# A change to a kernel

A Trainium2 kernel in raw Bass. Each change is traced through the code before it is run; then its result is given, and at the end why.

## The inputs

From the reference program:

~~~python
D_MODEL = 2048
BATCH = 1
SEQ = 256
DEPTH = 2
N_A_LAYERS = DEPTH // 2
N_B_LAYERS = DEPTH - N_A_LAYERS
SSM_WIDTH = D_MODEL // 2
SSM_GROUP = 16
SSM_GROUPS = SSM_WIDTH // SSM_GROUP
SSM_STATE = 64
DT_MIN = 0.001
DT_MAX = 0.1
N_HEADS = 16
HEAD_DIM = 128
N_KV_HEADS = 4
HEADS_PER_KV = N_HEADS // N_KV_HEADS
ATTN_WIDTH = N_HEADS * HEAD_DIM
KV_WIDTH = N_KV_HEADS * HEAD_DIM
N_BRANCH = 3
CMP_BLOCK = 32
CMP_STRIDE = 16
SEL_BLOCK = 64
N_SELECT = 16
WINDOW = 512
Q_BLOCK = 64
B_IN_WIDTH = ATTN_WIDTH * (1 + N_BRANCH) + N_BRANCH * N_HEADS
LN_EPS = 1e-5
DEEPNORM_ALPHA = (2 * DEPTH) ** 0.25
DEEPNORM_BETA = (8 * DEPTH) ** -0.25
MASK_VALUE = -1e30
FORCE_SCORE = 1e6
DEPTH_2 = 1
EPS = 1e-6
CHUNK = 64
A_HEADS = 8
A_DK = 128
A_DV = 128
A_WIDTH = A_HEADS * A_DV
B_QK_HEADS = 4
B_V_HEADS = 8
B_DK = 128
B_DV = 128
B_WIDTH = B_V_HEADS * B_DV
CONV = 4
B_CONV_CH = 2 * B_QK_HEADS * B_DK + B_WIDTH
MIX_WIDTH = A_WIDTH + B_WIDTH
P_HEADS = 8
N_KEYS = 128
P_DKEY = 256
def setup_inputs(seed=0):
    out = dict(first_inputs(seed))
    for name, value in second_inputs(seed + 1).items():
        if name != "x":
            out[name + "_2"] = value
    return out
def setup_inputs(seed=0):
    import zlib
    import numpy as np
    out = dict(_drawn_inputs(seed))
    spreads = {}
    factors = {'a_lam_re': 64.0,
     'a_lam_im': 29.016,
     'a_log_dt': 31.488,
     'a_b_re': 34.808,
     'a_b_im': 36.864,
     'a_c_re': 34.184,
     'a_c_im': 34.304,
     'a_b_glu': 61.037,
     'cmp_pos_k': 64.0,
     'cmp_pos_v': 8.0,
     'hgrn_norm_g_2': 57.886,
     'gdn_norm_g_2': 58.392,
     'final_norm_g_2': 24.596,
     'ffn_norm_g_2': 19.873}
    for name, (base, spread) in spreads.items():
        noise = np.random.default_rng([zlib.crc32(name.encode()), seed]).standard_normal(out[name].shape)
        drawn = base * np.exp(spread * noise) if base else spread * noise
        out[name] = jnp.asarray(drawn.astype(out[name].dtype))
    for name, factor in factors.items():
        out[name] = (out[name] * factor).astype(out[name].dtype)
    return out
~~~

## The kernel

This version passes the check below. Parts that the changes do not touch are left out, as marked.

~~~python
import itertools
from contextlib import ExitStack
import numpy as np
import concourse.bass as bass
from concourse import mybir
F32 = mybir.dt.float32
F32R = mybir.dt.float32r
BF16 = mybir.dt.bfloat16
U32 = mybir.dt.uint32
ALU = mybir.AluOpType
ACT = mybir.ActivationFunctionType
AX = mybir.AxisListType
P = 128
T = 256
TT = T // P
D = 2048
KC = D // P
# ... lines 18 to 21 left out
BANKS = 3
BANK = 512
E = D // 2
# ... lines 25 to 28 left out
NCMP, CSTRIDE, CBLOCK = (T - 32) // 16 + 1, 16, 32
SCALE = float(HD) ** -0.5
# ... lines 31 to 37 left out
BVH, BQH = 8, 4
# ... lines 39 to 43 left out
AT_KV = AT_A_OUT + N_A_OUT
# ... lines 45 to 48 left out
AT_WQ = AT_OUT2 + N_OUT2
AT_EXPERTS = AT_WQ + N_WQ
# ... lines 51 to 53 left out
SEGMENTS = (((AT_B_IN + 8, "weights", 0),)
            + tuple((AT_B_IN + 9 + n, "weights", 8 * (n % 3) + n // 3 - n) for n in range(24))
            + ((AT_IN2, "weights", 0),)
            + tuple((AT_IN2 + end, "weights", at - first) for first, end, at in IN2_TURNS)
# ... lines 58 to 76 left out
class Steps:
    def __init__(self, eng, own):
        self.eng, self.own, self.n = eng, own, {}
    def __call__(self, ins, sem=None):
        sem = self.own if sem is None else sem
        key = id(sem)
        self.n[key] = self.n.get(key, 0) + 1
        ins.then_inc(sem, 1)
        self.eng.wait_ge(sem, self.n[key])
class Kernel:
    def __init__(self, nc, ctx, ins, out):
        self.nc, self.ctx, self.ins, self.out, self.part = nc, ctx, ins, out, []
        self.mem = ctx.enter_context(nc.sbuf_tensor("mem", [P, MEM], F32))
        self.rounded = ctx.enter_context(nc.sbuf_tensor("rounded", [P, ROUNDED], F32R))
        self.ps = ctx.enter_context(nc.psum_tensor("ps", [P, 8, BANK], F32))
        self.landed = [self.sem(f"piece_landed_{s}") for s in range(RAW)]
        self.high_done = self.sem("high_done")
        self.low_done = self.sem("low_done")
        self.multiplied = self.sem("multiplied")
        self.bank_free = self.sem("bank_free")
        self.issued = 0
        self.vstep, self.astep, self.gstep = self.sem("vector_step"), self.sem("scalar_step"), self.sem("pool_step")
        self.steps = {}
        self.ident = self.at(-WORK0, P)
        self.iota = self.at(P - WORK0, P)
        self.spare = self.at(2 * P - WORK0, 8)
        self.part = []
# ... lines 104 to 107 left out
    def new_part(self):
# ... lines 109 to 111 left out
        for s in self.steps.values():
            s.n = {id(s.own): s.n.get(id(s.own), 0)}
    def at(self, off, n):
        assert WORK0 + off + n <= MEM, (off, n)
        return self.mem[:, WORK0 + off:WORK0 + off + n]
    def split_x(self, low, at=0, n=KC * T):
        return self.rounded[:, X_HIGH + at:X_HIGH + at + n], self.at(low, n // 2).bitcast(BF16)
    def split_small(self, low, n, at=0):
# ... lines 120 to 131 left out
    def stream(self, sp, upto, ahead=RAW):
        upto = min(PIECES * upto + ahead, PIECES * AT_EXPERTS + RAW)
        while self.issued < upto:
# ... lines 135 to 138 left out
            src = self.ins[name]
            groups = (end - i) // RAW
            if i >= RAW and groups >= 2:
                with sp.Fori(0, groups) as g:
                    for j in range(RAW):
                        sp.wait_ge(self.low_done, g * RAW + (i + j - RAW + 1))
                        sp.dma_start(self.raw((i + j) % RAW),
                                     src[bass.ds(g * RAW + (i + j + shift), 1)].rearrange("a p n -> (a p) n")
                                     ).then_inc(self.landed[(i + j) % RAW], 16)
                self.issued += groups * RAW
            else:
                if i >= RAW:
                    sp.wait_ge(self.low_done, i - RAW + 1)
                sp.dma_start(self.raw(i % RAW), src[i + shift]).then_inc(self.landed[i % RAW], 16)
# ... lines 153 to 162 left out
    def tiles(self, eng, n, body, loop=True):
        groups = n // BANKS if loop else 0
        done = 0
        if groups >= 2:
            with eng.Fori(0, groups) as g:
                for j in range(BANKS):
                    body(g * BANKS + j, j, g)
            done = groups * BANKS
# ... lines 171 to 187 left out
    def piece(self, pe, c, act, kind):
        t, part = divmod(c, PIECES)
        if part == 0:
            pe.wait_ge(self.bank_free, t + 1)
        pe.wait_ge(self.low_done, c + 1)
        self.piece_products(c, part, t % BANKS, act, kind).then_inc(self.multiplied, 1)
    def multiply(self, pe, first, n, act, kind, ready=None):
        def body(t, j, g):
            bank = (first + j) % BANKS
            pe.wait_ge(self.bank_free, g * BANKS + (first + j + 1))
            for part in range(PIECES):
                c = PIECES * (first + j) + part
                if ready is not None:
                    pe.wait_ge(ready, part + 1)
                pe.wait_ge(self.low_done, g * PIECES * BANKS + (c + 1))
                self.piece_products(c, part, bank, act, kind).then_inc(self.multiplied, 1)
        self.tiles(pe, n, body)
    def split_and_drain(self, eng, first, n, split, emit=None):
        def pieces(c, g):
            for part in range(PIECES):
                split(eng, PIECES * (first + c) + part, g, PIECES * BANKS)
        def drain(t, j, g):
            if emit:
                eng.wait_ge(self.multiplied, g * PIECES * BANKS + PIECES * (first + j + 1))
                emit((first + j) % BANKS, t).then_inc(self.bank_free, 1)
        def body(t, j, g):
            pieces(j + 1, g)
            drain(t, j, g)
# ... lines 216 to 228 stand in the diff
        return a.rearrange("p (c t n) -> p c t n", t=TT, n=P)[:, 4 * c:4 * c + 4, tt, :]
    def bank(self, b, tile):
        return self.ps[:, (tile % BANKS + b) % 8, :].rearrange("p (c n) -> p c n", n=P)
    def copy_turned(self, act, dst, full, high, tile):
        for b in range(8):
            act.wait_ge(full, b + 1)
            self.nc.scalar.copy(self.turned_bank(dst[0], b), self.bank(b, tile)).then_inc(high, 1)
    def low_turned(self, dve, dst, b, high, low, tile):
        dve.wait_ge(high, b + 1)
        self.nc.vector.tensor_tensor(self.turned_bank(dst[1], b), self.bank(b, tile), self.turned_bank(dst[0], b).bitcast(F32),
                                     ALU.subtract).then_inc(low, 1)
    def norm_moments(self, v, st, n, moments, var):
        for tt in range(TT):
            v(self.nc.vector.bn_aggr(moments[:, 2 * tt:2 * tt + 2], st[:, n * tt:n * tt + n]))
        self.nc.vector.tensor_scalar(moments[:, 4:6], moments[:, 1:4:2], LN_EPS, None, ALU.add).then_inc(var, 1)
    def norm_centre(self, v, x, g, moments, tt):
        xs = x[:, tt * D:(tt + 1) * D]
        v(self.nc.vector.scalar_tensor_tensor(out=xs, in0=xs, scalar=moments[:, 2 * tt:2 * tt + 1], in1=g,
                                              op0=ALU.subtract, op1=ALU.mult))
    def norm_scale(self, v, x, out, b, moments, tt, signal):
        v(self.nc.vector.scalar_tensor_tensor(out=out[:, tt * D:(tt + 1) * D], in0=x[:, tt * D:(tt + 1) * D],
                                              scalar=moments[:, 8 + tt:9 + tt], in1=b, op0=ALU.mult, op1=ALU.add), signal)
    def rms_scale(self, v, x, out, root, g, tt, signal):
# ... lines 252 to 258 stand in the diff
    def pieces(self, j):
        at = PIECES * (self.first + j)
        return range(at + (0 if j else RAW), at + PIECES)
    def drained(self, j):
        return self.first + j + 1 + BANKS
    def fetch(self, sp, upto):
        for i, (to, name, layer) in enumerate(self.loads):
            self.k.stream(sp, self.first + 2 + 2 * i, ahead=0)
            src = self.k.ins[name]
            sp.dma_start(to, src if layer is None else src[layer]).then_inc(self.rows_in, 16)
        self.k.stream(sp, upto)
        sp.wait_ge(self.rows_in, 16 * len(self.loads))
    def part(self, pe, part, low, value):
        pe.wait_ge(low, value)
        self.k.piece(pe, PIECES * self.first + part, self.act, "token")
    def multiply(self, pe):
        self.k.multiply(pe, self.first + 1, self.n - 1, self.act, "token")
    def first_high(self, act):
        for c in range(RAW):
            self.k.high(act, PIECES * self.first + c)
    def first_low(self, dve):
        for c in range(RAW):
            self.k.low(dve, PIECES * self.first + c)
    def high(self, act):
        k, n = self.k, self.n
        a = k.stepper(act, k.astep)
        def squares(j):
            act.wait_ge(k.bank_free, self.drained(j))
            for tt in range(TT):
                at = tt * D + j * 256
                a(k.nc.scalar.activation(self.stats[:, 64:320], self.dst[:, at:at + 256], ACT.Square,
                                         accum_out=self.stats[:, n * tt + j:n * tt + j + 1]), self.squared)
        for j in range(n):
            for c in self.pieces(j):
                k.high(act, c)
            if self.scale == 1.0 and j >= 2:
                squares(j - 2)
        if self.scale == 1.0:
            squares(n - 2)
        k.nc.scalar.activation(k.spare[:, 4:6], k.spare[:, 0:2], ACT.Sqrt)
        if self.scale == 1.0:
            squares(n - 1)
    def low(self, dve):
        k, n = self.k, self.n
# ... lines 303 to 312 stand in the diff
                k.nc.vector.scalar_tensor_tensor(
                    out=rows(self.dst, j - 1), in0=rows(self.x, j - 1), scalar=self.scale,
                    in1=k.ps[:, t % BANKS, :].rearrange("p (a n) -> p a n", a=TT), op0=ALU.mult,
                    op1=ALU.add).then_inc(k.bank_free, 1)
                if self.scale != 1.0:
                    dve.wait_ge(k.bank_free, self.drained(j - 1))
                    for tt in range(TT):
# ... lines 320 to 325 stand in the diff
NG = T // STEP
S5_TMP, S5_M0, S5_UZ, S5_COS, S5_SIN, S5_PAR = 0, 2048, 4096, 8192, 10240, 12288
S5_B, S5_B2, S5_BT, S5_CT, S5_XLOW, S5_M1 = 13312, 15360, 17408, 25600, 35840, 35840
S5_GEL, S5_H0, S5_SMALL = 13312, 37888, 38912
LN_G, LN_B, LN_ST = 16384, 18432, 20480
S5_GLOW, S5_YLOW, S5_SZ = S5_BT + 4096, S5_BT + 5120, S5_BT + 6144
def s5_mixer(k):
    nc, ps, ins = k.nc, k.ps, k.ins
# ... lines 334 to 357 left out
    rows, dst = k.at(8192, 4096), k.at(12288, 4096)
    xs, z_done, g_high, g_low, sig_done, y_done, y_high, y_low = (k.sem(n) for n in (
        "x_rows z_silu g_high g_low sigmoids y_gated y_high y_low").split())
    rows_in, stats = k.sem("ln_rows"), k.at(LN_ST, 48)
# ... lines 362 to 382 left out
    S_BANK, Y_BANK = (4, 0), (4, 6)
# ... lines 384 to 387 left out
    with nc.Block() as block:
# ... lines 389 to 401 left out
        def _(act):
# ... lines 403 to 422 left out
            def make_dense(out, src, sem):
                for part in range(2):
                    for f in range(2):
                        ins = nc.scalar.copy(dense_of(out, part, f), own(src, part, f))
# ... lines 427 to 451 left out
            for t in range(N_A_IN):
# ... lines 453 to 458 left out
                dst, src = uz[:, t * BANK:(t + 1) * BANK], ps[:, t % BANKS, :]
                if t < N_A_IN // 2:
                    dst = dst.rearrange("p (b l n) -> p b l n", b=2, l=STEP)
                    src = src.rearrange("p (b n l) -> p b l n", b=2, l=STEP)
                nc.scalar.copy(dst, src).then_inc(k.bank_free, 1)
# ... lines 464 to 479 left out
            for h in range(2):
                for s in range(4):
                    rows = slice(32 * s, 32 * s + 32)
                    dst = mats[h].rearrange("p (n c) -> p n c", c=P)[rows, :, 32 * s:32 * s + 32]
                    src = ps[rows, 2 + h, :].rearrange("p (n c) -> p n c", c=32)
                    nc.scalar.copy(dst, src).then_inc(m_copied, 1)
            act.wait_ge(skip_in, 16)
            for j in range(ECH):
                last = nc.scalar.mul(skips[:, j * P:(j + 1) * P], k.ident, small[:, j:j + 1])
# ... lines 489 to 496 left out
            for h in range(2):
                act.wait_ge(y_sum, 2 * h + 2)
                for n in range(2):
                    j = 4 * h + 2 * n
                    dst = gel[:, j * T:(j + 2) * T].rearrange("p (b n l) -> p b l n", b=2, l=STEP)
                    src = ps[:, Y_BANK[h] + n, :].rearrange("p (b l n) -> p b l n", b=2, l=STEP)
                    nc.scalar.activation(dst, src, ACT.Gelu_apprx_tanh).then_inc(gelu_done, 1)
# ... lines 504 to 507 left out
            for n in range(N_GLU):
# ... lines 509 to 511 left out
                for sub in range(4):
                    j = 4 * n + sub
                    last = nc.scalar.activation(sig[:, j * T:(j + 1) * T],
                                                ps[:, t % BANKS + 3 * (sub // 2), (sub % 2) * T:(sub % 2) * T + T],
                                               ACT.Sigmoid, bias=small[:, 8 + j:9 + j])
                    last.then_inc(k.bank_free if sub == 3 else sig_done, 1)
                act.wait_ge(y_done, n + 1)
                nc.scalar.copy(half(yy_parts[0], n), half(yy, n)).then_inc(y_high, 1)
                act.dma_start(k.at((LN_G, LN_B)[n], 2048), ins[("ln_g", "ln_b")[n]][0]).then_inc(rows_in, 16)
# ... lines 521 to 523 left out
        def _(pe):
            def turn(l):
                src = (bb, b2)[min(l, 1)]
# ... lines 527 to 529 left out
                for n in range(4):
                    if l:
                        pe.wait_ge(b_copied, 4 * (l - 1) + n + 1)
                    for j in range(4):
                        at = n * BANK + j * P
                        mm = nc.tensor.transpose(ps[:, 4 + n, j * P:(j + 1) * P], src[:, at:at + P], k.ident)
# ... lines 536 to 584 left out
            def gated_pieces(first, n, parts, low, glu):
                for t in range(first, first + n):
                    pe.wait_ge(k.bank_free, t + 1)
                    for part in range(PIECES):
# ... lines 589 to 591 left out
                        for i, kk, sub in itertools.product(range(3), range(ECH // PIECES), range(4 if glu else 2)):
                            c = part * (ECH // PIECES) + kk
                            if glu:
                                out = ps[:, t % BANKS + 3 * (sub // 2), (sub % 2) * T:(sub % 2) * T + T]
# ... lines 596 to 612 left out
            pe.wait_ge(k.bank_free, AT_A_IN + 6 + BANKS)
            kernels()
            pe.wait_ge(k.bank_free, AT_A_IN + N_A_IN + BANKS)
# ... lines 616 to 630 left out
        def _(dve):
# ... lines 632 to 635 left out
            tt, ts_, stt = nc.vector.tensor_tensor, nc.vector.tensor_scalar, nc.vector.scalar_tensor_tensor
# ... lines 637 to 760 left out
            def unit(h, sp):
                u = 2 * h + sp
                table = lambda a: a[:, 512 * u:512 * u + 512]
                by = [table(k.at(o, 2048)).rearrange("p (s x) -> p s x", s=2).unsqueeze(1).to_broadcast([P, 2, 2, 256])
# ... lines 765 to 797 left out
            for h in range(2):
                dve.wait_ge(sig_done, 3 * h + 3)
                dve.wait_ge(k.bank_free, AT_GLU + h + 1 + BANKS)
# ... lines 801 to 805 left out
            for n in range(N_A_OUT):
# ... lines 807 to 810 left out
                for tt_ in range(TT):
# ... lines 812 to 816 left out
                    else:
                        last.then_inc(k.bank_free, 1)
                dve.wait_ge(k.bank_free, t + 1 + BANKS)
# ... lines 820 to 822 left out
            dve.wait_ge(rows_in, 32)
# ... lines 824 to 826 left out
ATT_SRC, GATE_LOW, ATT_OUT, OUTS = ATT + 1024, ATT + 4992, ATT + 3776, 7
N_ATT = N_KV + N_B_IN
# ... lines 829 to 836 left out
    for tt in range(TT):
# ... lines 838 to 843 left out
def attention(k):
    nc, ps = k.nc, k.ps
# ... lines 846 to 848 left out
    first, n_pieces = PIECES * AT_KV, PIECES * N_ATT
# ... lines 850 to 856 left out
    src = [k.at(ATT_SRC + CBLOCK * n_cmp * i, CBLOCK * n_cmp) for i in range(2)]
# ... lines 858 to 871 left out
    (masks, c_scores, c_raised, c_exp, c_norm, s_ready, m_ready, e_ready, turned, c_turned, pt_ready, ct_ready, o_ready,
     o_read, z_ready, y_ready, full, split) = (k.sem("att_" + n) for n in (
# ... lines 874 to 876 left out
    var, root, normed, h_full, h_high, h_low = (k.sem("ln1_" + n) for n in "var root rows turned high low".split())
    def drained(s):
        return AT_KV + s + 1 + BANKS
# ... lines 880 to 882 left out
        tt, h = STEPS[i]
# ... lines 884 to 887 left out
        at = (tile + g // 2) * BANK + kb * 256 + (g % 2) * HD
# ... lines 889 to 894 left out
    with nc.Block() as block:
# ... lines 896 to 905 left out
        def _(pe):
# ... lines 907 to 924 left out
            def turn(i):
# ... lines 926 to 931 left out
                nc.tensor.transpose(ps[0:NCMP, 6 + i % 2, 384:512], ce[:, tt * 240 + h * 15:tt * 240 + h * 15 + 15],
                                    k.ident).then_inc(c_turned, 1)
# ... lines 934 to 953 left out
            def turn_rows(b, j):
                for c in range(2):
                    for tt in range(TT):
                        to = (2 * j + c) * T + tt * P
                        mm = nc.tensor.transpose(ps[:, b, c * T + tt * P:c * T + tt * P + P], q[:, to:to + P], k.ident)
                mm.then_inc(full, 1)
# ... lines 960 to 984 left out
            for j in range(HEADS // 2):
                upto(AT_CSCORES + PIECES * j)
                pe.wait_ge(c_out, 2)
                pe.wait_ge(k.bank_free, drained(N_KV + j))
# ... lines 989 to 1025 left out
        def _(act):
            a = k.stepper(act, k.astep)
            at = [0]
            def drain(s):
                act.wait_ge(k.multiplied, first + PIECES * (s + 1))
# ... lines 1031 to 1035 left out
                nc.scalar.copy(k.at(to, BANK), ps[:, (AT_KV + s) % BANKS, :]).then_inc(k.bank_free, 1)
# ... lines 1037 to 1060 left out
            def scale(i):
# ... lines 1062 to 1070 left out
            def silu(m, b0, b1):
                act.wait_ge(k.bank_free, drained(N_KV + 8 + 3 * m + b1 - 1))
# ... lines 1073 to 1078 left out
            k.copy_turned(act, hT, h_full, h_high, AT_KV)
# ... lines 1080 to 1099 left out
            for p in range(AT_STEP[0], n_pieces + 1):
                upto(p)
                if p in (AT_STEP[0] + 1, AT_STEP[0] + 2):
                    tt = p - AT_STEP[0] - 1
                    act.wait_ge(c_raised, tt + 1)
                    nc.scalar.activation(ce[:, tt * 240:(tt + 1) * 240], ce[:, tt * 240:(tt + 1) * 240], ACT.Exp,
                                         scale=SCALE).then_inc(c_exp, 1)
# ... lines 1107 to 1110 left out
                if p - 8 in AT_STEP:
                    scale(AT_STEP.index(p - 8))
# ... lines 1113 to 1117 left out
            def y_high(j):
                act.wait_ge(full, j + 1)
                act.wait_ge(k.multiplied, first + n_pieces - 3 + j // 2)
# ... lines 1121 to 1130 left out
        def _(dve):
# ... lines 1132 to 1134 left out
            def upto(p):
                for n in range(at[0], min(p + LOW_AHEAD, n_pieces)):
                    k.low(dve, first + n)
                at[0] = max(at[0], min(p + LOW_AHEAD, n_pieces))
            def raise_source(i):
                dve.wait_ge(small_in, 64)
                dve.wait_ge(k.bank_free, drained(2 * i + 1))
                tiles = kv[:, 2 * i * BANK:(2 * i + 2) * BANK].rearrange("p (h t) -> p h t", t=T)
                places = src[i].rearrange("p (l h b) -> p l h b", l=CBLOCK, h=KVH)
# ... lines 1144 to 1202 left out
            k.norm_scale(v, pre, h1, b, moments, 0, normed)
            k.norm_centre(v, pre, g, moments, 1)
            k.norm_scale(v, pre, h1, b, moments, 1, normed)
# ... lines 1206 to 1264 left out
FFN_G, FFN_ST, FIN_SQ = 4096, 6144, 6656
H2, MIX = 0, 4096
AF, AQ, AI = 8192, 10240, 12288
PRB, QKV, TOK = 14336, 18432, 22528
CM, UM, TM, QM = 14336, 16384, 18432, 20480
NM, AM, QKT = 26624, 28672, 30720
MASKS, GDN_SMALL, BA, W_BETA, BETA_LOW = 32768, 34176, 34752, 34784, 35040
# ... lines 1272 to 1283 left out
def second_mixers(k):
    nc, ps = k.nc, k.ps
# ... lines 1286 to 1291 left out
    first, n_pieces = PIECES * AT_IN2, PIECES * N_IN2
    w, ba, parts = k.at(W_BETA, KC * 16), k.at(BA, 32), k.split_small(BETA_LOW, KC * 16)
    src, qkv, tok, cw = k.at(PRB, 4096), k.at(QKV, 4096), k.at(TOK, 4096), k.at(GDN_SMALL, 64)
# ... lines 1295 to 1306 left out
    h3 = lambda a: a.rearrange("p (h d) -> p h d", h=BVH)
# ... lines 1308 to 1311 left out
    v_of = lambda tt: tok[:, tt * D + 1024:(tt + 1) * D]
# ... lines 1313 to 1328 left out
    (beta_done, soft_in, soft_exp, soft_add, soft_ln, a_exp, ss_in, ss_root, normed, qk_turned, qk_copied, gc_in, gc_sum,
     gc_copied, gb_ready, gr_sum, gr_read, d_ready, d_exp, e_ready, v_scaled) = (k.sem("gg_" + n) for n in (
         "beta low exp one_plus log a_exp squares roots normed qk_turned qk_copied g_ready gc_sum gc_copied g_spread "
# ... lines 1332 to 1339 left out
         "lb_ready sigmoids f_ready log_f centred exps scaled turned k_tokens att_ready att_masked ds_ready "
         "out_ready state_ready fac_in out_copied").split())
    squared, mean, root, gated, full, split = (k.sem("gn_" + n) for n in
                                               "squares means roots gated mix_turned mix_high".split())
    def drained(s):
        return AT_IN2 + s + 1 + BANKS
    def kind(n):
# ... lines 1347 to 1353 stand in the diff
        def _(sp):
            sp.dma_start(w, k.ins["w_beta"]).then_inc(w_in, 16)
            sp.dma_start(cw, k.ins["conv_w"]).then_inc(conv_in, 16)
            sp.dma_start(rows, k.ins["gdn_rows"]).then_inc(row_in, 16)
            sp.dma_start(masks[:, 0:4 * P], k.ins["masks2"][:, 0:4 * P]).then_inc(masks_in, 16)
            sp.dma_start(levels, k.ins["masks2"][:, 4 * P + CH:]).then_inc(masks_in, 16)
            sp.dma_start(lg[:, 0:16], k.ins["hgrn_lb"]).then_inc(lb_in, 16)
# ... lines 1361 to 1363 left out
            tail.fetch(sp, AT_WQ)
        @block.tensor
        def _(pe):
            at = [0]
            def upto(p):
                for n in range(at[0], p):
                    if n < PIECES:
                        pe.wait_ge(x_low, TT * (n + 1))
                    k.piece(pe, first + n, xT, kind(n))
                at[0] = max(at[0], p)
            def turn(n):
# ... lines 1375 to 1381 left out
                for j in range(4):
                    c = 4 * b + j
                    mm = nc.tensor.transpose(ps[:, bank, j * P:(j + 1) * P], qkv[:, c * T + tt * P:c * T + tt * P + P],
                                             k.ident)
# ... lines 1386 to 1393 left out
            k.turn_rows(pe, xn, normed_x, x_full, AT_IN2)
# ... lines 1395 to 1411 left out
            pe.wait_ge(normed, TT)
            pe.wait_ge(copied, 4)
            for n in range(4):
                for j in range(2):
                    for tt in range(TT):
                        c = 2 * n + j
                        mm = nc.tensor.transpose(ps[:, 4 + n, j * T + tt * P:j * T + tt * P + P],
                                                 tok[:, tt * D + c * P:tt * D + c * P + P], k.ident)
# ... lines 1420 to 1432 left out
            for f in range(2):
# ... lines 1434 to 1436 left out
                for n in range(8):
                    mm = nc.tensor.transpose(block_of(4 + 2 * f, n), cm[:, f * 1024 + n * P:f * 1024 + n * P + P], k.ident)
# ... lines 1439 to 1499 left out
            for n in range(4):
                for j in range(4):
                    tt, h = n // 2, 4 * (n % 2) + j
                    mm = nc.tensor.transpose(ps[:, 4 + n, j * P:(j + 1) * P], ka[:, h * T + tt * P:h * T + tt * P + P],
                                             k.ident)
# ... lines 1505 to 1507 left out
            pe.wait_ge(k.bank_free, drained(19))
# ... lines 1509 to 1534 left out
            def turn_mix(i):
# ... lines 1536 to 1540 left out
                for c in range(2):
                    for tt in range(TT):
                        kc = 2 * b + c
                        mm = nc.tensor.transpose(ps[:, MIX_BANKS[i], c * T + tt * P:c * T + tt * P + P],
                                                 mix[:, tt * D + kc * P:tt * D + kc * P + P], k.ident)
                mm.then_inc(full, 1)
# ... lines 1547 to 1560 left out
        def _(act):
            a = k.stepper(act, k.astep)
            at = [0]
            def drain(s):
                act.wait_ge(k.multiplied, first + PIECES * (s + 1))
                bank = ps[:, (AT_IN2 + s) % BANKS, :]
# ... lines 1567 to 1569 left out
                else:
                    dst = z[1 if s < 24 else 0].rearrange("p (t n) -> p t n", t=TT)
                    ins = nc.scalar.activation(dst[:, :, 256 * (s % 4):256 * (s % 4) + 256],
                                               bank.rearrange("p (t n) -> p t n", t=TT), ACT.Silu)
                ins.then_inc(k.bank_free, 1)
            def upto(p):
                for n in range(at[0], min(p + HIGH_AHEAD, n_pieces)):
                    k.high(act, first + n)
# ... lines 1578 to 1587 left out
            def turn_out(n):
                b, tt = divmod(n, 2)
                act.wait_ge(turned, n + 1)
                nc.scalar.copy(tok[:, tt * D + b * BANK:tt * D + (b + 1) * BANK],
# ... lines 1592 to 1594 left out
            for tt in range(TT):
                act.wait_ge(h2_ready, tt + 1)
                a(nc.scalar.activation(xn[:, tt * D:(tt + 1) * D], h2[:, tt * D:(tt + 1) * D], ACT.Square,
# ... lines 1598 to 1621 left out
            a(nc.scalar.activation(nm, nm, ACT.Exp, scale=-1.0), d_exp)
# ... lines 1623 to 1677 left out
            act.wait_ge(k.bank_free, drained(11))
# ... lines 1679 to 1697 left out
            def roots(i):
# ... lines 1699 to 1721 left out
            def mix_high(i):
                b = MIX_TURN[i]
                act.wait_ge(full, i + 1)
                act.wait_ge(k.multiplied, first + n_pieces - 3 + b // 2)
# ... lines 1726 to 1734 left out
        def _(pool):
# ... lines 1736 to 1740 left out
            for j in range(3, 16, 4):
                pool.wait_ge(k.bank_free, drained(j // 2))
# ... lines 1743 to 1750 left out
        def _(dve):
            v = k.stepper(dve, k.vstep)
            tt_, ts_, stt = nc.vector.tensor_tensor, nc.vector.tensor_scalar, nc.vector.scalar_tensor_tensor
# ... lines 1754 to 1758 left out
            def convolve(j):
# ... lines 1760 to 1762 left out
                dve.wait_ge(k.bank_free, drained(j // 2))
# ... lines 1764 to 1808 left out
            v(ts_(small["relu"], small["x"], 0.0, None, ALU.max))
            v(ts_(small["low"], small["x"], -1.0, None, ALU.mult))
# ... lines 1811 to 1813 left out
            v(ts_(small["ex"], small["ex"], 1.0, None, ALU.add), soft_add)
            dve.wait_ge(a_exp, 1)
            v(ts_(small["na"][:, 0:8], small["na"][:, 0:8], -1.0, None, ALU.mult))
# ... lines 1817 to 1820 left out
            v(ts_(oml, lb, -1.0, 1.0, ALU.mult, ALU.add))
# ... lines 1822 to 1838 left out
            v(ts_(am, nm, 0.0, None, ALU.min))
            upto(AT_GR + 1)
            v(ts_(nm, nm, 0.0, None, ALU.max), d_ready)
# ... lines 1842 to 1866 left out
            v(ts_(small["ss"], small["ss"], EPS, None, ALU.add), ss_in)
# ... lines 1868 to 1871 left out
            v(ts_(q_rs, q_rs, float(BDK) ** -0.5, None, ALU.mult))
            for tt in range(TT):
                v(tt_(qk4[:, tt], qk4[:, tt], small["rs"][:, tt * 8:tt * 8 + 8].unsqueeze(2).to_broadcast([P, 8, P]),
                      ALU.mult), normed)
# ... lines 1876 to 1879 left out
            for f in range(2):
                dve.wait_ge(kk_sum, f + 1)
                for b, dst in ((4 + f, nm), (6 + f, am)):
                    two = half(dst, f).rearrange("p (h r s) -> p h r s", h=BQH, r=2)
# ... lines 1884 to 1886 left out
            eye = k.ident.unsqueeze(1).to_broadcast([P, 8, P])
# ... lines 1888 to 1894 left out
            for f in range(2):
                dve.wait_ge(first_turned, f + 1)
                dve.wait_ge(conv_pool, 3 + f)
                if f == 1:
                    j = 14
                    dve.wait_ge(k.bank_free, drained(7))
                    x, y = src[:, j * T:(j + 1) * T], qkv[:, j * T:(j + 1) * T]
                    wj = [cw[:, 4 * j + n:4 * j + n + 1] for n in range(4)]
                    v(ts_(y, x, wj[3], None, ALU.mult))
# ... lines 1904 to 1934 left out
            v(tt_(h3(r), h3(wide(6)), spread("bg", 1), ALU.mult))
            v(tt_(r, v_of(1), r, ALU.subtract), r_ready)
            dve.wait_ge(qs_sum, 1)
            v(tt_(h3(oq), h3(wide(4)), spread("egc", 1), ALU.mult), qs_read)
            upto(AT_OUT1 - 1)
            dve.wait_ge(o_sum, 2)
            v(tt_(mix[:, D + 1024:2 * D], oq, wide(4), ALU.add), o1_out)
# ... lines 1942 to 1946 left out
            for f in range(2):
                upto(AT_OUT1 + 4 + f)
                dve.wait_ge(sig, 2 * f + 2)
                for h in range(4 * f, 4 * f + 4):
                    bh = hb[:, h * T:(h + 1) * T]
                    v(ts_(bh, bh, oml[:, h:h + 1], lb[:, h:h + 1], ALU.mult, ALU.add), f_ready if h % 4 == 3 else None)
# ... lines 1953 to 1965 left out
            for f in range(2):
                upto(AT_OUT1 + 13 + 2 * f)
                dve.wait_ge(k.bank_free, drained(15))
# ... lines 1969 to 1984 left out
            def means(i):
                v(ts_(nst[:, 32 + 16 * i:48 + 16 * i], nst[:, 16 * i:16 * i + 16], 1.0 / P, EPS, ALU.mult, ALU.add), mean)
            def one_over(i):
                v(nc.vector.reciprocal(nst[:, 96 + 16 * i:112 + 16 * i], nst[:, 64 + 16 * i:80 + 16 * i]))
            def rooted(i, tt):
                own = m3(mix[:, tt * D + i * 1024:tt * D + i * 1024 + 1024])
# ... lines 1991 to 1993 left out
            def gate(i, tt, at=0, n=1024):
                own = mix[:, tt * D + i * 1024 + at:tt * D + i * 1024 + at + n]
# ... lines 1996 to 2022 left out
            dve.wait_ge(k.bank_free, drained(23))
# ... lines 2024 to 2033 left out
            def gates_of(n):
                dve.wait_ge(k.bank_free, drained(24 + n))
# ... lines 2036 to 2070 left out
    v(vector.max_index(index[:, 0:8], out[:, 0:8], values))
    v(vector.match_replace(values, out[:, 0:8], values, LOWEST))
    v(vector.max(out[:, 8:16], values))
    v(vector.max_index(index[:, 8:16], out[:, 8:16], values))
def peer(k):
    nc, ps = k.nc, k.ps
    hT = k.split_x(HN_LOW)
    h3, hn, f_st = k.at(H3, 4096), k.at(0, 4096), k.at(FFN_ST, 64)
# ... lines 2079 to 2084 stand in the diff
    fin = k.at(6144, 64)
    packed, pack_done = k.at(WG, 2048).bitcast(BF16), k.sem("ex_packed")
    qry, subk, sc = k.at(QRY, 4096), k.at(SUBK, 2048), k.at(SC, 4096)
    cand, starts = k.at(CAND, 16 * CANDS), k.at(CAND + 16 * CANDS, 16)
    limit = k.at(CAND + 16 * CANDS + 16, 1).bitcast(U32)
    at = lambda i, n=512: k.at(TOPS + 512 * i, n)
    top, top_i, top_f = at(0), at(1).bitcast(U32), at(2)
    best, pos, half_u, e1, e2, gate, pf = (at(3 + i, 256) for i in range(7))
# ... lines 2093 to 2113 left out
    PER = 2 * PIECES * BODY
# ... lines 2115 to 2138 left out
    with nc.Block() as block:
        @block.sync
        def _(sp):
            def load(c, tile, part, m=0, looped=False):
                sp.wait_ge(k.low_done, m * PER + (c - RAW + 1))
                at_ = PIECES * tile + part
                src = (k.ins["experts"][bass.ds(m * PER + at_, 1)].rearrange("a p n -> (a p) n") if looped
                       else k.ins["experts"][at_])
                sp.dma_start(k.raw(c % RAW), src).then_inc(k.landed[c % RAW], 16)
# ... lines 2148 to 2155 left out
            sp.dma_start(k.h3_rows, h3).then_inc(k.spilled, 16)
# ... lines 2157 to 2163 left out
            sp.dma_start(k.out[:, 0:D], final[:, 0:D]).then_inc(out_stored, 16)
            sp.wait_ge(out_first, 3)
            sp.wait_ge(out_second, 1)
            sp.dma_start(k.out[:, D:2 * D], final[:, D:2 * D]).then_inc(out_stored, 16)
            sp.wait_ge(out_stored, 16 * TT)
        @block.tensor
        def _(pe):
            def scores(h):
                pe.wait_ge(k.bank_free, AT_WQ + h + 1 + BANKS)
# ... lines 2173 to 2210 left out
            def turn(i):
# ... lines 2212 to 2214 left out
                for tt in range(TT):
                    mm = nc.tensor.transpose(ps[:, 3 + i, tt * P:(tt + 1) * P], (e1, e2, gate)[i][:, tt * P:(tt + 1) * P],
                                             k.ident)
# ... lines 2218 to 2253 left out
                                                  stop=((j < WITH_UP or j == PAIRS - 1) and half == 1 and
                                                        i == 2 - 2 * tt),
                                                  skip_group_check=True)
                        mm.then_inc(k.multiplied if tt else y_full, 1)
            def step(j, m, looped):
                if j < WITH_UP:
                    up(j + LEAD, m, looped)
# ... lines 2261 to 2267 stand in the diff
                    for part in range(PIECES):
                        pe.wait_ge(h_low, TT * (part + 1))
                        k.piece(pe, PIECES * AT_WQ + part, hT, "channel")
                else:
                    k.multiply(pe, AT_WQ + h, 1, hT, "channel")
                if h:
                    scores(h - 1)
            up(0, 0, False)
# ... lines 2276 to 2288 left out
        def _(act):
# ... lines 2290 to 2303 left out
            def row(n):
# ... lines 2305 to 2309 left out
                a(nc.scalar.activation(dist[n % 2], k.iota, ACT.Abs, bias=e1t[:, t:t + 1], scale=-1.0))
                nc.scalar.activation(rows[b][:, PER_GROUP * P - P:], dist[n % 2], ACT.Relu, bias=gt[:, t:t + 1],
                                     scale=-2.0).then_inc(last_row, 1)
# ... lines 2313 to 2336 left out
            nc.scalar.activation(f_st[:, 20:22], f_st[:, 18:20], ACT.Sqrt).then_inc(f_root, 1)
            for c in range(PIECES * AT_WQ, PIECES * AT_WQ + RAW):
                k.high(act, c)
            k.copy_turned(act, hT, h_full, h_high, AT_WQ)
            k.high(act, PIECES * AT_WQ + RAW)
            for h in range(PH):
                if h + 1 < PH:
                    for c in range(PIECES * (AT_WQ + h + 1), PIECES * (AT_WQ + h + 2)):
# ... lines 2345 to 2347 left out
                act.wait_ge(k.multiplied, PIECES * (AT_WQ + h + 1))
                nc.scalar.copy(qry[:, h * BANK:(h + 1) * BANK], ps[:, (AT_WQ + h) % BANKS, :]).then_inc(k.bank_free, 1)
# ... lines 2350 to 2378 left out
            for n in range(2 * PIECES):
                part, tt = divmod(n, TT)
                act.wait_ge(y_free, 8 * WITH_UP + n + 1)
                to = tt * D + part * BANK
# ... lines 2383 to 2389 left out
            nc.scalar.mul(final[:, D:D + 3 * BANK], final[:, D:D + 3 * BANK], fin[:, 15:16]).then_inc(out_second, 1)
        @block.vector
        def _(dve):
            v = k.stepper(dve, k.vstep)
            tt_, ts_ = nc.vector.tensor_tensor, nc.vector.tensor_scalar
# ... lines 2395 to 2404 left out
                    best_row(h, n)
                    low(1)
            for at_, i0, ni, nj in SECTIONS:
                v(ts_(starts[:, i0:i0 + ni], k.iota[:, 0:ni], float(nj), float(at_), ALU.mult, ALU.add))
            v(nc.vector.memset(limit, 31))
            v(nc.vector.tensor_reduce(f_st[:, 16:18], f_st[:, 0:16].rearrange("p (t n) -> p t n", t=TT), AX.X, ALU.add))
            v(ts_(f_st[:, 18:20], f_st[:, 16:18], 1.0 / D, EPS, ALU.mult, ALU.add), f_mean)
# ... lines 2412 to 2418 stand in the diff
                for tt in range(TT):
                    k.low_turned(dve, hT, PIECES * tt + n, h_high, h_low, AT_WQ)
            for h in range(PH):
                for n in range(PIECES):
                    if h or n >= RAW:
                        k.low(dve, PIECES * (AT_WQ + h) + n)
                    if h >= 3:
# ... lines 2426 to 2456 left out
            def pick(places, op, marks, values, dst):
                for f in range(2):
# ... lines 2459 to 2465 left out
                    v(nc.vector.tensor_reduce(r3(dst)[:, own], b4, AX.X, ALU.add), chosen if f else None)
                    low(1)
            pick(pf, ALU.is_ge, starts, s3, e1)
            v(ts_(half_u, pos, 4, None, ALU.logical_shift_right))
# ... lines 2470 to 2480 left out
            for i, dst in enumerate((e1t, e2t, gt)):
                dve.wait_ge(turned, i + 1)
                v(nc.vector.tensor_copy(dst, ps[:, 3 + i, 0:T]), e_out)
# ... lines 2484 to 2489 left out
            for n in range(GATE_GROUPS):
# ... lines 2491 to 2493 left out
                for j in range(PER_GROUP - 1):
                    t = n * PER_GROUP + j
                    last = ts_(rows[b][:, j * P:(j + 1) * P], k.iota, e1t[:, t:t + 1], gt[:, t:t + 1],
# ... lines 2497 to 2512 left out
            def collect(j, m, looped, part):
                for tt in range(TT):
# ... lines 2515 to 2522 left out
                    a = tt * D + part * BANK
# ... lines 2524 to 2555 left out
            v(ts_(fin[:, 10:12], fin[:, 8:10], 1.0 / D, EPS, ALU.mult, ALU.add), fin_mean)
            dve.wait_ge(fin_root, 1)
            v(nc.vector.reciprocal(fin[:, 14:16], fin[:, 12:14]), fin_recip)
            def last_part(tt):
                at = slice(tt * D + 3 * BANK, (tt + 1) * D)
                nc.vector.scalar_tensor_tensor(out=final[:, at], in0=y[:, at], scalar=fin[:, 14 + tt:15 + tt],
                                               in1=f_rows[:, 3 * BANK:], op0=ALU.mult, op1=ALU.mult).then_inc(out_first, 1)
            ts_(final[:, 0:3 * BANK], final[:, 0:3 * BANK], fin[:, 14:15], None, ALU.mult).then_inc(out_first, 1)
# ... lines 2564 to 2571 left out
def host_arrays(v):
# ... lines 2573 to 2597 left out
    weights = [tiles(v["a_w_in"][0], 256), tiles(v["a_w_glu"][0], 512), tiles(v["a_w_out"][0], 512),
               tiles(v["kv_w"], 256), tiles(b_in[:, :8192], 256), tiles(v["b_w_out"][0], 256),
               tiles(w2[:, :7168], 256), tiles(v["w_out_2"][0], 256),
               tiles(v["peer_w_query_2"][0].reshape(D, D), 256)]
    u = v["peer_u_2"][0].reshape(P, PAIRS, 2, PIECES, KC // PIECES, P).transpose(1, 3, 5, 4, 2, 0)
    u = u.reshape(PAIRS, PIECES, P, PIECE)
    vt = v["peer_v_2"][0].reshape(P, PAIRS, 2, PIECES, D // PIECES).transpose(1, 3, 0, 2, 4)
# ... lines 2605 to 2613 left out
    arrays = {
# ... lines 2615 to 2630 left out
        "attn_norm_g_2": spread(v["attn_norm_g_2"][0]), "ffn_norm_g_2": spread(v["ffn_norm_g_2"][0]),
# ... lines 2632 to 2642 left out
def build(nc, shapes):
    ins = {name: nc.dram_tensor(name, shape, F32, kind="ExternalInput").ap() for name, shape in shapes.items()}
    out = nc.dram_tensor("out", (P, TT * D), F32, kind="ExternalOutput").ap()
    with ExitStack() as ctx:
        program(Kernel(nc, ctx, ins, out))
def kernel(**inputs):
# ... lines 2649 to 2654 left out
    return np.asarray(got).reshape(P, TT, D).transpose(1, 0, 2).reshape(1, T, D)
~~~

## The check

Each version is built for the chip and then run in the instruction-level simulator with its race detector on. The run must end, and the outputs must be finite and agree with the reference within bounds. A version can fail by a data race, a semaphore race, a deadlock, NaN or inf, wrong values, a read of memory that it has not written, or a refusal by the build. The simulator fills memory that was never written with NaN and refuses most reads of bytes that still belong to an earlier tile.

## Change 1, to the kernel above

~~~diff
--- before.py
+++ after.py
@@ -216,13 +216,17 @@
         pieces(0, 0)
         self.tiles(eng, n - 1, body, first > 0)
         drain(n - 1, n - 1, 0)
-    def turn_rows(self, pe, src, ready, full, tile):
+    def turn_rows(self, pe, src, ready, full, tile, by=None):
         for tt in range(TT):
             pe.wait_ge(ready, tt + 1)
             for b in range(4):
                 for i in range(4):
                     at = tt * D + (4 * b + i) * P
-                    mm = self.nc.tensor.transpose(self.ps[:, (tile % BANKS + 4 * tt + b) % 8, i * P:(i + 1) * P], src[:, at:at + P], self.ident)
+                    out = self.ps[:, (tile % BANKS + 4 * tt + b) % 8, i * P:(i + 1) * P]
+                    if by is None:
+                        mm = self.nc.tensor.transpose(out, src[:, at:at + P], self.ident)
+                    else:
+                        mm = self.nc.tensor.matmul(out, src[:, at:at + P], by[:, tt * P:(tt + 1) * P], start=True, stop=True)
                 mm.then_inc(full, 1)
     def turned_bank(self, a, b):
         tt, c = divmod(b, 4)
@@ -252,7 +256,8 @@
         v(self.nc.vector.scalar_tensor_tensor(out=out[:, tt * D:(tt + 1) * D], in0=x[:, tt * D:(tt + 1) * D], scalar=root,
                                               in1=g, op0=ALU.mult, op1=ALU.mult), signal)
 class Residual:
-    def __init__(self, k, first, n, act, x, scale, dst, stats, loads):
+    def __init__(self, k, first, n, act, x, scale, dst, stats, loads, factor=None):
+        self.factor = factor
         self.k, self.first, self.n, self.act, self.x, self.scale, self.dst = k, first, n, act, x, scale, dst
         self.stats, self.loads = stats, loads
         self.rows_in, self.squared = k.sem(f"rows_in_{first}"), k.sem(f"squared_{first}")
@@ -303,10 +308,21 @@
         v = k.stepper(dve, k.vstep)
         def rows(a, j):
             return a.rearrange("p (a n) -> p a n", a=TT)[:, :, j * 256:(j + 1) * 256]
+        def factored(j):
+            if j == 0:
+                dve.wait_ge(self.rows_in, 16)
+            dve.wait_ge(k.bank_free, self.drained(j))
+            for tt in range(TT):
+                at = tt * D + j * 256
+                v(k.nc.vector.tensor_tensor(self.factor[1][:, at:at + 256], self.dst[:, at:at + 256],
+                                            self.factor[0][:, j * 256:(j + 1) * 256], ALU.mult))
         for j in range(n + 1):
             if j < n:
                 for c in self.pieces(j):
                     k.low(dve, c)
+            if self.factor is not None and j >= 4:
+                for f in {4: (0, 1), 5: (2, 3), 6: (4,), 7: (5,)}.get(j, ()):
+                    factored(f)
             if j:
                 t = self.first + j - 1
                 dve.wait_ge(k.multiplied, PIECES * (t + 1))
@@ -320,6 +336,9 @@
                         at = 6 * n * tt + 6 * (j - 1)
                         own = tt * D + (j - 1) * 256
                         v(k.nc.vector.bn_stats(self.stats[:, at:at + 6], self.dst[:, own:own + 256]))
+        if self.factor is not None:
+            factored(n - 2)
+            factored(n - 1)
 MAGIC = float(3 << 22)
 TWO_PI = (6.28125, 0.00193500518798828125, 3.0199159819e-07)
 STEP = 4
@@ -1347,7 +1366,7 @@
         return "channel" if n < 16 * PIECES else "token"
     low = k.sem("mix_low")
     tail = Residual(k, AT_OUT2, N_OUT2, mixT, k.at(H2, 4096), 1.0, k.at(H3, 4096), k.at(FFN_ST, 320),
-                    ((k.at(FFN_G, 2048), "ffn_norm_g_2", None),))
+                    ((k.at(FFN_G, 2048), "ffn_norm_g_2", None),), (k.at(FFN_G, 2048), k.at(0, 4096)))
     MIX_TURN, MIX_BANKS = (0, 1, 2, 4, 5, 3, 6, 7), (4, 5, 6, 7, 3, 4, 5, 6)
     with nc.Block() as block:
         @block.sync
@@ -2079,6 +2098,7 @@
     k.h3_rows = nc.dram_tensor("h3_rows", (P, TT * D), F32, kind="Internal").ap()
     k.spilled, f_mean, f_root, normed, h_full, h_high, h_low = (k.sem("fn_" + n) for n in (
         "rows_spilled means roots rows turned high low").split())
+    roots = k.at(FFN_G, 2 * P)
     final, f_rows = k.at(0, 4096), k.at(4096, 2048)
     fin_in, fin_squared, fin_mean, fin_root, fin_recip, fin_scaled, out_first, out_second, out_stored = (
         k.sem("fin_" + n) for n in "rows squares means roots reciprocals scaled first second stored".split())
@@ -2261,7 +2281,7 @@
                 down(j, m, looped)
                 if j == BODY - 1 and not looped:
                     pe.wait_ge(pack_done, PIECES)
-            k.turn_rows(pe, hn, normed, h_full, AT_WQ)
+            k.turn_rows(pe, hn, normed, h_full, AT_WQ, roots)
             pe.wait_ge(keys_in, 16)
             for h in range(PH):
                 if h == 0:
@@ -2412,7 +2432,7 @@
             dve.wait_ge(f_root, 1)
             v(nc.vector.reciprocal(f_st[:, 22:24], f_st[:, 20:22]))
             for tt in range(TT):
-                k.rms_scale(v, h3, hn, f_st[:, 22 + tt:23 + tt], k.at(FFN_G, 2048), tt, normed)
+                v(ts_(roots[:, tt * P:(tt + 1) * P], k.ident, f_st[:, 22 + tt:23 + tt], None, ALU.mult), normed)
             for n in range(PIECES):
                 if n < RAW:
                     k.low(dve, PIECES * AT_WQ + n)
~~~

### Trace

1. Hunks in order.
 - `turn_rows` gains `by`. With it, each PSUM slice of bank `(tile % BANKS + 4 * tt + b) % 8` gets a matmul by `by[:, tt*P:...]` instead of a transpose.
 - `Residual` gains `factor`.
 - `low` gains `factored(j)`, which waits `rows_in` and `bank_free`, reads `dst` and `factor[0]`, and writes `factor[1]`. It is called at trips 4 to 7 and twice after the loop.
 - `tail` passes `(k.at(FFN_G, 2048), k.at(0, 4096))`.
 - `peer` names `roots = k.at(FFN_G, 256)`.
 - `k.turn_rows` in `peer` passes `roots`.
 - `rms_scale` is replaced by `ts_(roots..., k.ident, f_st[:, 22+tt])`, still signalling `normed`.

2. Arithmetic. Before, `hn = h3 * root * g`, then transposed. Now `hn = h3 * g`, and the matmul gives out[m, t] = sum over p of hn[p, m] * diag[p, t] = hn[t, m] * root[t], the transposed normalised row. `lhsT` is `src[:, at:at+P]` (128 x 128) and the moving operand is `roots[:, tt*P:(tt+1)*P]`. `f_st[:, 22+tt]` is the per-partition reciprocal root for half tt, so the diagonal matches that half's rows. Off-diagonal terms are zero times finite rows. Values agree up to fp32 rounding.

3. Is the matmul legal? Operands are F32 in SBUF at partition 0; the output is 128 F32 columns within one 2 KiB bank. Four such matmuls share a bank, each with `start=True, stop=True`. The Trainium skill's PSUM page says `first_mm` clears has_written bits over the whole bank but leaves data alone, and no matmul here adds to an earlier slice. So slices 0 to 2 survive the start of slice 3. `mm.then_inc(full, 1)` sits on the fourth, and the TensorE page states matmuls complete in program order. That closes the bank's signal.

4. Trips of `low` in `tail`. `f_st[:, 0:16]` split in two halves gives n = 8. The loop runs j = 0..8, and the drain of tile j-1 follows `factored` in each trip.
 - j = 4: f = 0, 1; tiles 0..2 drained in trips 1..3.
 - j = 5: f = 2, 3; tile 3 drained in trip 4.
 - j = 6: f = 4, drained in trip 5. j = 7: f = 5, drained in trip 6.
 - j = 8: no entry, so nothing.
 - After the loop: 6 and 7, drained in trips 7 and 8.
 All eight column blocks are covered once. Each wait `drained(j) = first + j + 1 + BANKS` is the same count that `squares(j)` uses on ScalarE, and its increment is already issued earlier on the same VectorE queue. No wait lies ahead of its own increment.

5. Does `factor[1]` damage something live? `k.at(0, 4096)` is H2, since `H2, MIX = 0, 4096`, and H2 is the residual input `self.x`. Block f of x is read only by the `scalar_tensor_tensor` of trip f+1, which increments `bank_free`. `factored(f)` waits for that increment before writing columns f*256..f*256+256 in both halves. For f = 0 at trip 4, x blocks 3..7 are still unread, but columns 0..255 and 2048..2303 do not touch them. For f = 5 at trip 7, blocks 6 and 7 are untouched too. The overwrite follows the read by a completion wait, so the aliasing is ordered.

6. Is `dst` complete when read? The same `scalar_tensor_tensor` writes `rows(self.dst, j-1)` for both halves, and its completion is the awaited `bank_free`. ScalarE's `squares` only reads dst, so two readers coexist.

7. Is g in FFN_G in time? `fetch` issues the g DMA after `stream(first + 2, ahead=0)`, with +16 on `rows_in`, and `loads` has one entry. `factored(0)` runs first of all and waits `rows_in` >= 16, the full count; the skill's DMA page says the full 16 means all data landed. Later f values follow on the same queue. Can the wait hang? The stream before that DMA needs `low_done` only for pieces up to tile first+1, and VectorE has issued low work through tile 4 at that point. The SP queue can reach the DMA, so it closes. FFN_G lies over MIX, but that DMA's place is unchanged.

8. Same-engine hazards: each `tensor_tensor` goes through `v`, which increments `vstep` and waits. `Residual.low` already made `v` from the same stepper, and the count is kept under the engine's own semaphore. The last writes of hn are complete before VectorE leaves the block.

9. `roots` at 4096..4351 overwrites part of g. Readers of g are now only `factored`, all complete by `vstep` waits on the same engine in the earlier block. `f_st[:, 22:24]` is written by a reciprocal under `v`, which waits. `k.ident` is constant. Each `ts_` writes 128 columns, increments `normed`, and the stepper waits on it. TensorE waits `normed` >= tt+1 before reading half tt of roots and hn; the second `ts_` writes columns 128..255, disjoint from what the first half reads. The hn writes precede `normed` on VectorE, so the same wait orders them.

10. Lifetime of `roots`: FFN_G used to be free once `normed` reached 2, but now must live until the eighth bank is turned. The printed later writer is `f_rows = k.at(4096, 2048)`, the final norm's rows, and `final` at 0 shares the lifetime of hn, already read by TensorE before. The load of `f_rows` and the values of HN_LOW, SUBK and QRY are on left-out lines; no printed line places a writer over 4096..4351 during the turn. `qry` copies wait on query products that follow the turn. Nothing printed breaks it.

11. Between the blocks, hn must survive from the tail to the turn. In `peer` the printed first writers of 0..4095 are `final`, at the end. h3's spill reads H3, untouched by this change. `rms_scale`'s removal takes away its two `normed` increments, which the new `ts_` pair replaces one for one.

12. Weighing: no certain fault was found. The riskiest new access is the write of h3*g over H2 while later blocks of H2 are still to be read; `dve.wait_ge(k.bank_free, self.drained(j))` together with the disjoint columns closes it. The residual risk is an unseen writer over FFN_G during the turn. The forecast is that the version passes.

Verdict before the run: it passes the check (chance of passing: 86 in 100).

### Result

The version passed the check.

## Why change 1 passed

A near version deadlocked:

~~~text
DeadlockException: Deadlock detected!
simulate(): machine quiescent with 42 timeline(s) still parked — deadlock:
  core 0 I-16526: parked on SemWait { wait: SyncWait { sync_type: semaphore, id: 104, ant_name: Some("low_done"), wait_mode: sem_ge_imm, wait_value: Some(405), wait_reg: None }, receive_overhead_ns: 29 }
  core 0 I-165
~~~

From that version to this one:

~~~diff
--- before.py
+++ after.py
@@ -322,5 +322,5 @@
                     k.low(dve, c)
             if self.factor is not None and j >= 4:
-                for f in {4: (0, 1), 5: (2, 3), 6: (4, 5)}.get(j, (j - 1,)) if j < n else ():
+                for f in {4: (0, 1), 5: (2, 3), 6: (4,), 7: (5,)}.get(j, ()):
                     factored(f)
             if j:
@@ -338,4 +338,5 @@
                         v(k.nc.vector.bn_stats(self.stats[:, at:at + 6], self.dst[:, own:own + 256]))
         if self.factor is not None:
+            factored(n - 2)
             factored(n - 1)
 MAGIC = float(3 << 22)
~~~

The easiest place to break is VectorE waiting for an increment that its own later instruction supplies. `factored(f)` begins with `dve.wait_ge(k.bank_free, self.drained(f))`. Tile f's increment comes from the `scalar_tensor_tensor` of trip f+1, and that instruction stands after the `factored` calls of its trip. So trip j may call only f up to j-2.

The table `{4: (0, 1), 5: (2, 3), 6: (4,), 7: (5,)}` reaches f = 1, 3, 4 and 5 in trips 4 to 7, within the limits 2, 3, 4 and 5. Blocks 6 and 7 follow the loop, after trips 7 and 8.

The near version called `factored(5)` in trip 6, ahead of trip 6's own drain of tile 5. VectorE would park there; its default `(j - 1,)` would have done the same with f = 6 in trip 7. With VectorE stopped, no further `k.low` raises `low_done`. The parked wait for `low_done` 405 is likely one consequence; the cut message does not show the VectorE wait itself.

The rule comes from the code: one queue cannot pass a wait whose increment it issues later. The same wait, with disjoint columns, also keeps the overwrite of H2 behind its reads.

On a chip. No chip run of this version is shown, and a pass in the simulator leaves that open.

The trace in hindsight. The forecast was right. Step 4 decided it: its trip-by-trip list puts every drain before the `factored` call that waits for it, and recounts correctly. Step 5's column and block numbers also hold. Step 2's agreement "up to fp32 rounding" was partly a guess about the matmul path; the result settles that values stay within the check's bounds. Step 10 rested on left-out lines for later writers over FFN_G, and step 11 on printed lines only for hn's survival; the pass settles both for the simulator. The near version's fault is the self-wait that step 4 excluded, though step 12 named the H2 overwrite as the riskiest access.

To carry over. When work is slotted into a software-pipelined loop behind a semaphore wait, check for each trip that the awaited increment is issued before that wait on the same engine's queue, not later in the same trip.
